# A change to a kernel

A Trainium2 kernel in raw Bass. Each change is traced through the code before it is run; then its result is given, and at the end why.

## The inputs

From the reference program:

~~~python
D_MODEL = 1024
BATCH = 1
SEQ = 2048
DEPTH = 1
MIX_WIDTH = D_MODEL
RET_WIDTH = MIX_WIDTH // 2
CONV_WIDTH = MIX_WIDTH - RET_WIDTH
RET_HEADS = 4
RET_HEAD_DIM = RET_WIDTH // RET_HEADS
CHUNK = 128
CONV_KERNEL = 31
MEM_LEN = 256
XATTN_HEADS = 4
XATTN_HEAD_DIM = D_MODEL // XATTN_HEADS
D_FF = 4 * D_MODEL
ROPE_THETA = 10000.0
EPS = 1e-6
IN_COLS = 4 * RET_WIDTH + 2 * CONV_WIDTH
kernel_name = "hybrid_retention_conformer_xattn_block"
_drawn_inputs = setup_inputs
def setup_inputs(seed: int = 0) -> dict:
    key = jax.random.key(seed)
    ks = jax.random.split(key, 24)
    f32 = jnp.float32
    def nrm(k, shape, scale):
        return jax.random.normal(k, shape, f32) * scale
    def gain(k, shape):
        return 1.0 + 0.05 * jax.random.normal(k, shape, f32)
    g0 = 1.0 - 2.0 ** (-5.0 - np.arange(RET_HEADS, dtype=np.float32))
    base_logit = jnp.asarray(np.log(g0) - np.log1p(-g0), f32)
    return {
        "x": jax.random.normal(ks[0], (BATCH, SEQ, D_MODEL), f32),
        "mem": jax.random.normal(ks[1], (BATCH, MEM_LEN, D_MODEL), f32),
        "positions": jnp.broadcast_to(jnp.arange(SEQ, dtype=jnp.int32), (BATCH, SEQ)),
        "mix_norm_w": gain(ks[2], (DEPTH, D_MODEL)),
        "w_in": nrm(ks[3], (DEPTH, D_MODEL, IN_COLS), D_MODEL ** -0.5),
        "ret_decay_f": base_logit[None] + 0.1 * jax.random.normal(ks[4], (DEPTH, RET_HEADS), f32),
        "ret_decay_b": base_logit[None] + 0.1 * jax.random.normal(ks[5], (DEPTH, RET_HEADS), f32),
        "ret_gn_w": gain(ks[6], (DEPTH, RET_WIDTH)),
        "ret_gn_b": nrm(ks[7], (DEPTH, RET_WIDTH), 0.02),
        "conv_w": nrm(ks[8], (DEPTH, CONV_KERNEL, 1, CONV_WIDTH), CONV_KERNEL ** -0.5),
        "conv_b": nrm(ks[9], (DEPTH, CONV_WIDTH), 0.02),
        "conv_ln_w": gain(ks[10], (DEPTH, CONV_WIDTH)),
        "conv_ln_b": nrm(ks[11], (DEPTH, CONV_WIDTH), 0.02),
        "w_out": nrm(ks[12], (DEPTH, MIX_WIDTH, D_MODEL), MIX_WIDTH ** -0.5),
        "xattn_norm_w": gain(ks[13], (DEPTH, D_MODEL)),
        "mem_norm_w": gain(ks[14], (DEPTH, D_MODEL)),
        "w_xq": nrm(ks[15], (DEPTH, D_MODEL, D_MODEL), D_MODEL ** -0.5),
        "w_xkv": nrm(ks[16], (DEPTH, D_MODEL, 2 * D_MODEL), D_MODEL ** -0.5),
        "w_xo": nrm(ks[17], (DEPTH, D_MODEL, D_MODEL), D_MODEL ** -0.5),
        "mlp_norm_w": gain(ks[18], (DEPTH, D_MODEL)),
        "w_ff1": nrm(ks[19], (DEPTH, D_MODEL, D_FF), D_MODEL ** -0.5),
        "w_ff2": nrm(ks[20], (DEPTH, D_FF, D_MODEL), D_FF ** -0.5),
        "final_norm_w": gain(ks[21], (D_MODEL,)),
    }
def setup_inputs(seed=0):
    import zlib
    import numpy as np
    out = dict(_drawn_inputs(seed))
    spreads = {}
    factors = {'ret_gn_w': 2.829,
     'ret_gn_b': 7.245,
     'conv_b': 3.812,
     'conv_ln_b': 6.903,
     'xattn_norm_w': 8.0,
     'mem_norm_w': 8.0,
     'mlp_norm_w': 6.601}
    for name, (base, spread) in spreads.items():
        noise = np.random.default_rng([zlib.crc32(name.encode()), seed]).standard_normal(out[name].shape)
        drawn = base * np.exp(spread * noise) if base else spread * noise
        out[name] = __import__('jax').numpy.asarray(drawn.astype(out[name].dtype))
    for name, factor in factors.items():
        out[name] = (out[name] * factor).astype(out[name].dtype)
    return out
~~~

## The kernel

This version passes the check below. Parts that the changes do not touch are left out, as marked.

~~~python
from contextlib import ExitStack
import numpy as np
import concourse.bass as bass
from concourse import mybir
F32 = mybir.dt.float32
F32R = mybir.dt.float32r
I32 = mybir.dt.int32
ALU = mybir.AluOpType
ACT = mybir.ActivationFunctionType
AX = mybir.AxisListType
P = 128
ROPE_THETA = 10000.0
# ... lines 13 to 15 left out
def build(nc, x, mem, positions, mix_norm_w, w_in, ret_decay_f, ret_decay_b, ret_gn_w, ret_gn_b,
          conv_w, conv_b, conv_ln_w, conv_ln_b, w_out, xattn_norm_w, mem_norm_w,
          w_xq, w_xkv, w_xo, mlp_norm_w, w_ff1, w_ff2, final_norm_w, rope_freq, out):
    S, D = x.shape[1], x.shape[2]
    M = mem.shape[1]
    KT = D // P
    NC = 512
    NS = S // NC
    HALF = S // 2
# ... lines 25 to 27 left out
    CT = CW // P
    TAPS = conv_w.shape[1]
    PAD = TAPS // 2
    HEADS = ret_decay_f.shape[1]
    HD = R // HEADS
    CH = S // P
    XH = 4
    XHD = D // XH
    FF = w_ff1.shape[2]
    FG = FF // D
    KSCALE = float(HD) ** -0.5
# ... lines 39 to 52 stand in the diff
    BP = len(SPLIT)
    PB = GP // 4
    G_HALF0 = HEADS * GP
    G_XO = NH * KT
    G_FF = G_XO + NH * KT
    G_PER_HALF = G_FF + FG * 2 * NH * KT
    J_HALF0 = HEADS * BP
# ... lines 60 to 66 left out
    proj_d = nc.dram_tensor("proj_d", [16, P, S], F32).ap()
    conv_d = nc.dram_tensor("conv_d", [CT, P, S], F32).ap()
    y_d = nc.dram_tensor("y_d", [KT, P, S], F32).ap()
    wqk_d = nc.dram_tensor("wqk_d", [XH, 2, P, KT, M], F32).ap()
    vwo_d = nc.dram_tensor("vwo_d", [2, KT, P, D], F32).ap()
    tab_d = nc.dram_tensor("tab_d", [2, P, S], F32).ap()
    es = ExitStack()
    with es:
        def sem(name):
            return es.enter_context(nc.semaphore(name))
        def alloc(stack, name, shape, dt):
            return stack.enter_context(nc.sbuf_tensor(name, shape, dt))
        ident = alloc(es, "ident", [P, P], F32)
        mean_mat = alloc(es, "mean_mat", [P, P], F32)
        sel = alloc(es, "sel", [P, P], F32)
        vec = alloc(es, "vec", [P, 60], F32)
        taps = alloc(es, "taps", [P, TAPS * CT], F32)
        cols = alloc(es, "cols", [P, 8], F32)
        eps, freq, half_pi, io_c = cols[:, 0:1], cols[:, 1:2], cols[:, 2:3], cols[:, 3:5]
        dec = alloc(es, "dec", [P, 2, HEADS], F32)
        lg = alloc(es, "lg", [P, 6, 2, HEADS], F32)
        zeta = alloc(es, "zeta", [P, 2, HEADS], F32)
        gch = alloc(es, "gch", [P, 2, HEADS], F32)
        junk = alloc(es, "junk", [P, 8], F32)
        mx, nb, sm, ri = (alloc(es, n, [P, 8], F32) for n in ("mx", "nb", "sm", "ri"))
        rt, rtx, nrt = (alloc(es, n, [P, 8], F32) for n in ("rt", "rtx", "nrt"))
        alloc(es, "to_4096", [P, 16], F32)
        with ExitStack() as over:
            wraw = alloc(over, "wraw", [P, 2, KT, P], F32)
        wrr = alloc(es, "wrr", [P, 2, KT, P], F32R)
        whi = alloc(es, "whi", [P, 2, KT, P], F32R)
        wlo = alloc(es, "wlo", [P, 2, KT, P], F32R)
        V_MIX, V_MEM, V_XN, V_MLP, V_FIN, V_CB, V_LNW, V_LNB, V_GNW, V_GNB = 0, 8, 16, 24, 32, 40, 44, 48, 52, 56
        ps = es.enter_context(nc.psum_tensor("ps", [P, 8, NC], F32))
        with ExitStack() as s1:
            xhi = alloc(s1, "xhi", [P, KT, NS, NC], F32R)
            xlo = alloc(s1, "xlo", [P, KT, NS, NC], F32R)
            mhi = alloc(s1, "mhi", [P, KT, M], F32R)
            mlo = alloc(s1, "mlo", [P, KT, M], F32R)
            with ExitStack() as s0:
                xt = alloc(s0, "xt", [P, 2, 4, D], F32)
                memt = alloc(s0, "memt", [P, 2, D], F32)
# ... lines 109 to 114 stand in the diff
            with ExitStack() as over:
                pos_i = alloc(over, "pos_i", [P, NC], I32)
# ... lines 117 to 124 stand in the diff
                return alloc(s2, name, list(shape), dt)
            qb_, qsb, vb, gb = (b2(n) for n in ("q_in", "q_sw", "v_in", "g_in"))
            q_rot_b, k_rot_b, q_f, q_b = (b2(n) for n in ("q_rot", "k_rot", "q_f", "q_b"))
            k_tok, v_tok, v_f, v_b = (b2(n, (P, CH, P)) for n in ("k_tok", "v_tok", "v_f", "v_b"))
            sT = b2("sT", (P, CH, P))
            io_t = sT[:, 0:3, :]
            y_b = b2("y_b", (P, NS, NC))
            st_f = b2("st_f", (P, CH, P))
            dmask = b2("dmask", (P, HEADS, P))
            xi_f, xi_b = b2("xi_f", (P, HEADS, P)), b2("xi_b", (P, HEADS, P))
            rec = b2("rec", (P, NC))
            st_b = b2("st_b", (P, CH, P))
            io_s = b2("io_s", (P, 2, P))
            cos_t, sin_t = b2("cos_t"), b2("sin_t")
            kb_, ksb = b2("k_in"), b2("k_sw")
            sg = b2("sg", (P, NS, NC))
            w1 = b2("w1", (P, 2, NC))
            cv = b2("cv", (P, CT, NC))
            cv_w = b2("cv_w", (P, 2, NC))
            cv_r = b2("cv_r", (P, NC))
        with ExitStack() as s3:
            def b3(name, shape, dt=F32, stack=s3):
                return alloc(stack, name, list(shape), dt)
            with ExitStack() as over:
                y_stage = b3("y_stage", (P, KT, NH, NC), F32, over)
            bhi, ahi, alo = (b3(n, (P, KT, NH, NC), F32R) for n in ("bhi", "ahi", "alo"))
            with ExitStack() as over:
                zfin = b3("zfin", (P, KT, NH, NC), F32, over)
            blo = b3("blo", (P, KT, NH, NC), F32R)
            res = b3("res", (P, KT, NH, NC))
            with ExitStack() as over:
                xs = b3("xs", (P, 2, 8, P), F32, over)
            wb = b3("wb", (P, 2, KT, P), F32R)
            rows = b3("rows", (P, 2, D))
            rstd = b3("rstd", (P, NH, NC))
            sq = b3("sq", (P, 2, NC))
            ssq = b3("ssq", (P, NH, NC))
            z = b3("z", (P, 2, NC))
            pr = sq[:, :, :].rearrange("p u (t m) -> p u t m", t=2)
            Y_ORDER = [4, 5, 6, 7, 0, 1, 2, 3]
            REGION = ((wrr, wb), (whi, wlo))
# ... lines 166 to 170 left out
        w_hi = sem("w_hi")
        w_ready = sem("w_ready")
        mm_done = sem("mm_done")
# ... lines 174 to 181 left out
        conv_step, acc_st = sem("conv_step"), sem("acc_st")
        st_st = [sem(f"st_st{n}") for n in range(NS)]
        kv_hi = sem("kv_hi")
        wt_hi, o_mm, m_mm = sem("wt_hi"), sem("o_mm"), sem("m_mm")
# ... lines 186 to 193 left out
        def wait_alone(eng, which, value):
            eng.wait_ge(which, value)
            eng.sem_inc(passed, 1)
# ... lines 197 to 206 left out
        tab_in, tab, tab_sin, tab_st = (sem(n) for n in ("tab_in", "tab", "tab_sin", "tab_st"))
        dec_in, iot, dec_dve, dec_act = (sem(n) for n in ("dec_in", "iot", "dec_dve", "dec_act"))
        l_tab, dpos, dlin, zero_st = sem("l_tab"), sem("dpos"), sem("dlin"), sem("zero_st")
        p_qs, p_ks, p_qf = sem("p_qs"), sem("p_ks"), sem("p_qf")
        r_q, r_k, q_rot, k_rot = sem("r_q"), sem("r_k"), sem("q_rotd"), sem("k_rotd")
        kt_mm, vt_mm, kt_ev, vt_ev = sem("kt_mm"), sem("vt_mm"), sem("kt_ev"), sem("vt_ev")
        v2 = sem("v2")
# ... lines 214 to 235 left out
        def _(sp):
            def load_weights(j, slot, src):
                sp.wait_ge(w_ready, j + 1)
                sp.dma_start(wraw[:, slot, :, :], src.rearrange("(k p) m -> p k m", p=P)).then_inc(w_full[slot], 16)
            def load_x(n):
                for t in range(4):
                    at = n * NC + t * P
                    sp.dma_start(xt[:, n % 2, t, :], x[0, at:at + P, :]).then_inc(x_in[n % 2][t], 16)
            load_x(0)
            def columns(slot, src):
                sp.dma_start(wraw[:, slot, :, :], src.rearrange("(k p) m -> p k m", p=P)).then_inc(w_full[slot], 16)
# ... lines 247 to 253 stand in the diff
                columns(1, w_xkv[0, :, bass.ds((KT + 2 * c) * P, P)])
            def proj_loads(c):
                split_of(c, "V0")
                columns(1, in_cols(c, "a"))
                split_of(c, "b")
                columns(0, w_xkv[0, :, bass.ds((KT + 2 * c + 1) * P, P)])
# ... lines 260 to 281 stand in the diff
            load_x(1)
            first_values(0)
            sp.dma_start(freq[:, :], rope_freq).then_inc(tab_in, 16)
            sp.dma_start(dec[:, 0, :], ret_decay_f[0:1, :].to_broadcast([P, HEADS])).then_inc(dec_in, 16)
            sp.dma_start(dec[:, 1, :], ret_decay_b[0:1, :].to_broadcast([P, HEADS])).then_inc(dec_in, 16)
            sp.wait_ge(xt_mm, KT)
# ... lines 288 to 291 left out
            with sp.Fori(1, HEADS) as c:
                sp.wait_ge(mm_done, GP * (c - 1) + GI["T1"] + 2)
                columns(0, in_cols(c, "b"))
                split_of(c - 1, "g")
# ... lines 296 to 298 left out
            def load_k(h):
                sp.dma_start(kb_[:, :], proj_d[4 + h]).then_inc(l_k, 16)
                sp.dma_start(ksb[0:H2, :], proj_d[4 + h, H2:P]).then_inc(l_ks, 16)
                sp.dma_start(ksb[H2:P, :], proj_d[4 + h, 0:H2]).then_inc(l_ks, 16)
# ... lines 303 to 307 left out
                sp.dma_start(qsb[H2:P, :], proj_d[h, 0:H2]).then_inc(l_qs, 16)
            def load_g(h):
                sp.dma_start(gb[:, :], proj_d[12 + h]).then_inc(l_g, 16)
            def load_conv(n):
                sp.dma_start(cv[:, :, :], conv_chunk(conv_d, n)).then_inc(c_in, 16)
            def conv_chunk(d, n):
# ... lines 314 to 327 stand in the diff
            load_g(0)
            for n in range(NS):
                sp.wait_ge(st_st[n], 1 + 16 * 4 * HEADS)
            leave_phase(sp)
            sp.wait_ge(phase, 5 * 1)
            load_conv(0)
# ... lines 334 to 336 left out
            load_k(1)
# ... lines 338 to 341 left out
            for h in range(HEADS):
# ... lines 343 to 345 left out
                if h + 2 < HEADS:
                    sp.wait_ge(k_rot, h + 2)
                    load_k(h + 2)
# ... lines 349 to 361 left out
                sp.dma_start(y_d[h, :, n * NC:S], y_b[:, n:NS, :].rearrange("p a b -> p (a b)")).then_inc(y_st, 16)
# ... lines 363 to 370 left out
            for h in range(2):
# ... lines 372 to 394 left out
                sp.wait_ge(w_ready, J + KT + 2)
                sp.wait_ge(xr_mm, 16 * h + 16)
                load_keys(0)
                sp.wait_ge(mm_done, G + G_XO)
# ... lines 399 to 406 left out
                for i in range(2, KT // 2):
                    for s in range(2):
                        sp.wait_ge(mm_done, G + G_XO + 4 * (i - 2) + (4 if i == 2 else 2 * s + 2))
                        load_values(i, s)
                sp.wait_ge(mm_done, G + G_XO + 12)
                with sp.Fori(0, FG) as g:
                    with sp.Fori(0, KT // 2) as i:
                        for s in range(2):
                            load_weights(J + J_FF + 16 * g + 2 * i + s, s,
                                         w_ff1[0, :, bass.ds((KT * g + 2 * i + s) * P, P)])
                    with sp.Fori(0, KT // 2) as i:
                        for s in range(2):
                            load_weights(J + J_FF + 16 * g + KT + 2 * i + s, s,
                                         w_ff2[0, bass.ds(g * D, D), bass.ds((2 * i + s) * P, P)])
        @block.gpsimd
        def _(pool):
# ... lines 423 to 433 left out
            pool.memset(junk[:, 2:3], 0.0).then_inc(w_ready, 2)
            def split_weights(j, full, slot, used, which=mm_done):
                pool.wait_ge(w_full[slot], full)
                if used is not None:
                    wait_alone(pool, which, used)
                pool.tensor_scalar(whi[:, slot, :, :], wraw[:, slot, :, :], 1.0, 0.0, ALU.mult, ALU.add).then_inc(w_hi, 1)
                pool.wait_ge(w_hi, j + 1)
                pool.tensor_tensor(wlo[:, slot, :, :], wraw[:, slot, :, :], whi[:, slot, :, :],
                                   ALU.subtract).then_inc(w_ready, 1)
            def proj_split(c, name, used, which=mm_done):
                split_weights(BP * c + SPLIT[name], 16 * FILLS * c + 16 * NTH[name] + 16, SLOT[name], used, which)
            def done(c, item):
                return GP * c + GI[item] + 1
# ... lines 447 to 451 left out
            proj_split(0, "b", None)
            pool.wait_ge(x_rc, 2)
            pool.tensor_scalar(memt[:, 1, :], memt[:, 1, :], rx[:, 17:18], None, ALU.mult).then_inc(x_high, 1)
            scale_x(1, 3)
            proj_split(0, "V0", None)
            scale_x(2, 4)
            scale_x(3, 5)
            def proj_splits(c):
# ... lines 460 to 472 stand in the diff
                proj_split(c, "V0", done(c - 1, "g3"))
                proj_splits(c)
            leave_phase(pool)
            def swapped_k(h):
                pool.wait_ge(l_ks, 32 * h + 32)
                pool.tensor_tensor(ksb[:, :], ksb[:, :], sin_t[:, :], ALU.mult).then_inc(p_ks, 1)
            def swapped_q(h):
                pool.wait_ge(l_qs, 32 * h + 32)
                pool.tensor_tensor(qsb[:, :], qsb[:, :], sin_t[:, :], ALU.mult).then_inc(p_qs, 1)
            def decayed_q(h):
                pool.wait_ge(q_rot, h + 1)
                if not isinstance(h, int) or h:
                    pool.wait_ge(y_mm, 4 * h)
                for dst, xi in ((q_f, xi_f), (q_b, xi_b)):
                    pool.tensor_tensor(dst[:, :].rearrange("p (c q) -> p c q", q=P),
                                       q_rot_b[:, :].rearrange("p (c q) -> p c q", q=P),
                                       xi[:, bass.ds(h, 1), :].to_broadcast([P, CH, P]), ALU.mult).then_inc(p_qf, 1)
# ... lines 490 to 493 left out
            def gated(h):
                for i in range(4):
                    pool.wait_ge(gate, 4 * h + i + 1)
                    pool.wait_ge(y_aff, 4 * h + i + 1)
                    dst = y_stage[:, HEADS - 1, i, :] if isinstance(h, int) and h == HEADS - 1 and i < NH else y_b[:, i, :]
# ... lines 499 to 503 left out
            pool.wait_ge(l_tab, 32)
            swapped_k(0)
            pool.wait_ge(mm_done, G_HALF0)
            pool.wait_ge(bank_free, G_HALF0 + G0)
# ... lines 508 to 518 left out
            pool.tensor_tensor(qsb[:, :], qsb[:, :], sin_t[:, :], ALU.mult).then_inc(p_qs, 1)
# ... lines 520 to 522 left out
            for s in range(2):
                split_weights(J_HALF0 + s, 16 * FILLS * HEADS + 16, s, G_HALF0)
# ... lines 525 to 557 left out
        def _(pe):
            def gemm(bank, slot, hi, lo, n, before=None, order=range(KT), block=None, whi=whi, wlo=wlo):
                o = ps[:, bank, 0:n]
                if block is not None:
                    pe.wait_ge(w_hi, block + 1)
                for k in order:
                    if before is not None:
                        before(k)
                    nc.tensor.matmul(o, whi[:, slot, k, :], hi(k), start=(k == order[0]), stop=False)
                    nc.tensor.matmul(o, whi[:, slot, k, :], lo(k), start=False, stop=False)
                if block is not None:
                    pe.wait_ge(w_ready, block + 3)
                for k in order:
                    last = nc.tensor.matmul(o, wlo[:, slot, k, :], hi(k), start=False, stop=(k == order[-1]))
                last.then_inc(mm_done, 1)
# ... lines 573 to 577 left out
            pe.transpose(ps[:, 5, 0:TAPS * CT], trow[0:TAPS * CT, :],
                         ident[0:TAPS * CT, 0:TAPS * CT]).then_inc(vec_mm, 1)
# ... lines 580 to 597 left out
            def flat(w, slot):
                return w[:, slot, :, :].rearrange("p k m -> p (k m)")
            def projections(c):
                def bank_taken(g):
                    if not isinstance(c, int) or g >= 4:
                        pe.wait_ge(proj_free[g % 4], PB * c + g // 4)
                def columns(name, n):
                    g = GI[f"{name}{n}"]
                    bank_taken(g)
                    gemm(g % 4, SLOT[name], lambda k: xhi[:, k, n, :], lambda k: xlo[:, k, n, :], NC,
                         block=BP * c + SPLIT[name] if n == 0 else None)
                def memory(name):
                    g = GI[name]
                    bank_taken(g)
                    gemm(g % 4, SLOT[name], lambda k: mhi[:, k, :], lambda k: mlo[:, k, :], M, block=BP * c + SPLIT[name])
# ... lines 613 to 629 stand in the diff
                    pe.wait_ge(w_full[slot], 16 * FILLS * c + 16 * NTH[f"Q{r}"] + 16)
                    for half in range(2):
                        bank_taken(g + half)
                        for k in range(4):
                            tr = pe.transpose(ps[:, (g + half) % 4, k * P:(k + 1) * P], wraw[:, slot, 4 * half + k, :], ident[:, :])
                        tr.then_inc(mm_done, 1)
                def keys_in(r):
                    slot, first, last = SLOT[f"Q{r}"], r == 0, r == 1
                    bank_left(pe, c, f"T{r}", 1)
                    bank_left(pe, c, f"K{r}")
                    kh, kl = khl[:, r, 0, :], khl[:, r, 1, :]
                    for k in range(KT):
                        if r == 0 and k % 2 == 0:
                            pe.wait_ge(pre_lo, 1 + 8 * c + k // 2 + 1)
                        high, low = (flat(w, slot)[:, k * P:(k + 1) * P] for w in (whi, wlo))
                        o = ps[:, 4 + k // 2, (k % 2) * M:(k % 2 + 1) * M]
                        nc.tensor.matmul(o, high, kh, start=first and k % 2 == 0, stop=False)
                        nc.tensor.matmul(o, high, kl, start=False, stop=False)
                        mm = nc.tensor.matmul(o, low, kh, start=False, stop=last and k % 2 == 1)
                    mm.then_inc(m_mm, 1)
                for item in ORDER:
                    kind, n = item[0], int(item[1])
                    if isinstance(c, int):
                        if item == "b0":
                            turn_x(0, 0, 2)
                            pe.wait_ge(xt_free, KT)
                        elif item == "b1":
# ... lines 657 to 664 left out
                    elif kind == "O":
# ... lines 666 to 670 left out
                    else:
                        columns(kind, n)
# ... lines 673 to 676 left out
            def key_tokens(h):
                pe.wait_ge(k_rot, h + 1)
                for i in range(4):
                    for c in range(4):
                        cc = 4 * i + c
                        last = pe.transpose(ps[:, 4 + i, c * P:(c + 1) * P], k_rot_b[:, cc * P:(cc + 1) * P], ident[:, :])
                    last.then_inc(kt_mm, 1)
            def value_tokens(h):
                pe.wait_ge(l_v, 16 * h + 16)
                for i in range(4):
                    pe.wait_ge(kt_ev, 4 * h + i + 1)
                    for c in range(4):
                        cc = 4 * i + c
                        last = pe.transpose(ps[:, 4 + i, c * P:(c + 1) * P], vb[:, cc * P:(cc + 1) * P], ident[:, :])
                    last.then_inc(vt_mm, 1)
            def core(h):
                pe.wait_ge(v2, 2 * h + 1)
# ... lines 694 to 696 left out
                for i in range(4):
                    for c in range(4):
                        cc = 4 * i + c
                        last = pe.matmul(ps[:, i, c * P:(c + 1) * P], k_tok[:, cc, :], v_f[:, cc, :], start=True, stop=True)
                    last.then_inc(kvf_mm, 1)
                pe.wait_ge(v2, 2 * h + 2)
                if not isinstance(h, int) or h:
                    pe.wait_ge(y_mul, 1 + 4 * h)
                for i in reversed(range(4)):
                    for c in range(4):
                        cc = 4 * i + c
                        last = pe.matmul(ps[:, 4 + i, c * P:(c + 1) * P], k_tok[:, cc, :], v_b[:, cc, :], start=True, stop=True)
                    last.then_inc(kvb_mm, 1)
                pe.wait_ge(q_rot, h + 1)
                pe.wait_ge(f_scan, 15 * h + 15)
                for i in range(4):
                    for c in range(4):
                        cc = 4 * i + c
                        last = pe.matmul(ps[:, i, c * P:(c + 1) * P], k_rot_b[:, cc * P:(cc + 1) * P],
                                         q_rot_b[:, cc * P:(cc + 1) * P], start=True, stop=True)
                    last.then_inc(s_mm, 1)
                pe.wait_ge(b_scan, 15 * h + 15)
                pe.wait_ge(p_qf, 2 * h + 2)
                for i in range(4):
                    pe.wait_ge(s_ev, 4 * h + i + 1)
                    for c in range(4):
# ... lines 723 to 726 left out
                        last = pe.matmul(o, st_b[:, cc, :], q_b[:, cc * P:(cc + 1) * P], start=False, stop=True)
                    last.then_inc(y_mm, 1)
# ... lines 729 to 731 left out
            def norms(h):
                pe.wait_ge(c_in, 16 * h + 16)
                pe.wait_ge(cen, 4 * h + 4)
                for c in range(CT):
                    last = pe.matmul(ps[:, 1, :], mean_mat[:, :], cv[:, c, :], start=(c == 0), stop=(c == CT - 1))
                last.then_inc(c_me, 1)
# ... lines 738 to 766 left out
            for h in range(2):
# ... lines 768 to 799 left out
                def scores(U):
                    hh, u = U // 4, U % 4
                    n = u // 2
                    high, low = (w[:, :, :, :].rearrange("p s k m -> p (s k m)") for w in REGION[hh % 2])
# ... lines 804 to 810 left out
                    for t in range(2):
                        o = ps[:, 4 + U % 2, t * M:(t + 1) * M]
                        tt = 2 * (u % 2) + t
                        for k in range(KT):
# ... lines 815 to 819 left out
                            last = pe.matmul(o, b, high[:, k * M:(k + 1) * M], start=False, stop=(k == KT - 1))
                    last.then_inc(sc_mm, 1)
                def turn_probs(U):
                    pe.wait_ge(p_nrm, 2 * (16 * h + U) + 2)
                    pe.wait_ge(pt_lo, 16 * h + U + 1)
                    for m in range(2):
                        for t in range(2):
                            last = pe.transpose(ps[:, 6 + U % 2, (2 * m + t) * P:(2 * m + t + 1) * P],
                                                pr[:, U % 2, t, m * P:(m + 1) * P], ident[:, :])
                    last.then_inc(pt_mm, 1)
                def token_sums():
                    pe.wait_ge(ss_done, 2 + Q_PER_HALF * h + 16)
                    pe.wait_ge(xr_cp, 16 * h + 16)
                    for n in range(NH):
                        for t in range(4):
                            last = pe.matmul(ps[:, 7, 4 * n + t:4 * n + t + 1], ssq[:, n, t * P:(t + 1) * P],
                                             mean_mat[:, 0:1], start=True, stop=True)
                    last.then_inc(n_mm, 2)
# ... lines 838 to 842 left out
                def out_product(i, idx):
# ... lines 844 to 847 left out
                    high, low = REGION[i % 2]
                    gemm(idx, s, lambda k: ahi[:, k, n, :], lambda k: alo[:, k, n, :], NC,
                         (lambda k: pe.wait_ge(pt_lo, 16 * h + 4 * (k // 2) + 4 + 2 * n)) if i == 0 and s == 0 else None,
                         whi=high, wlo=low)
# ... lines 852 to 881 left out
                for n in range(NH):
                    pe.wait_ge(zf, 16 * h + (16 if h == 0 else 8 * n + 8))
                    for t in range(4):
# ... lines 885 to 887 left out
                        for k in range(KT):
                            last = pe.transpose(ps[:, 4 + 2 * (t % 2) + k // 4, (k % 4) * P:(k % 4 + 1) * P],
                                                zfin[:, k, n, t * P:(t + 1) * P], ident[:, :])
                            if k % 4 == 3:
                                last.then_inc(f_tr, 1)
# ... lines 893 to 898 left out
        def _(act):
# ... lines 900 to 906 left out
            act.dma_start(trow[0:TAPS * CT, :], conv_w.rearrange("a t b (c p) -> (a t b c) p", p=P)).then_inc(vec_in, 16)
# ... lines 908 to 910 left out
            def square(src, to, done):
                if done >= 2:
                    act.wait_ge(x_sq, done - 1)
                act.activation(sqj[:, done % 2, :], src, ACT.Square, accum_out=ssx[:, to:to + 1]).then_inc(x_sq, 1)
# ... lines 915 to 918 left out
            def root(first, last, count):
                act.wait_ge(x_sq, count)
                act.activation(rx[:, first:last], ssx[:, first:last], ACT.Sqrt, bias=eps[:, :], scale=1.0 / D).then_inc(x_rt, 1)
# ... lines 922 to 947 left out
            with act.Fori(0, HEADS) as c:
                def evacuated(name, n):
                    g = GI[f"{name}{n}"]
                    act.wait_ge(mm_done, GP * c + g + 1)
                    return ps[:, g % 4, :], proj_free[g % 4]
                def store(name, tile, *chunks):
                    for n in chunks:
                        if name == "q":
                            bank_left(act, c, f"a{n}")
                        else:
                            act.wait_ge(st_st[n], 1 + 64 * c + 16 * "qkvg".index(name))
                        src, left = evacuated(name, n)
                        act.activation(st[:, n, :], src, ACT.Copy).then_inc(left, 1)
                        bank_left(act, c, f"{name}{n}")
                        act.dma_start(proj_d[tile + c, :, n * NC:(n + 1) * NC], st[:, n, :]).then_inc(st_st[n], 16)
                def gate(n):
                    act.wait_ge(st_st[n], 1 + 64 * c)
                    src, left = evacuated("b", n)
                    act.activation(st[:, n, :], src, ACT.Sigmoid).then_inc(left, 1)
                def high(name, dst):
                    g = GI[name]
                    act.wait_ge(mm_done, GP * c + g + 1)
                    act.activation(dst, ps[:, g % 4, 0:M], ACT.Copy).then_inc(kv_hi, 1)
                def query_high(r):
                    slot, g = SLOT[f"Q{r}"], GI[f"T{r}"]
                    for half in range(2):
                        act.wait_ge(mm_done, GP * c + g + half + 1)
                        act.activation(whi[:, slot, 4 * half:4 * half + 4, :].rearrange("p k m -> p (k m)"),
                                       ps[:, (g + half) % 4, :], ACT.Copy).then_inc(wt_hi, 1)
# ... lines 977 to 986 left out
                def made(first):
                    for m in range(first, first + 2):
                        made_high(m)
                    for m in range(first, first + 2):
                        made_store(m)
                act.wait_ge(tab_st, 1 + 32 * c)
                wait_alone(act, m_mm, 1 + 2 * c)
                act.dma_start(pos_i[:, :], positions[0:1, bass.ds(c * NC, NC)].to_broadcast([P, NC])).then_inc(tab_in, 16)
                gate(0)
                gate(1)
                wait_alone(act, o_mm, 1 + 2 * c)
                high("V0", vhl[:, 0, 0, :])
                gate(2)
                gate(3)
                act.wait_ge(tab, 9 * c + 9)
                act.activation(ang[:, :], ang[:, :], ACT.Sin).then_inc(tab_sin, 1)
                act.activation(turns[:, :], turns[:, :], ACT.Sin, bias=half_pi[:, :], scale=-1.0).then_inc(tab_sin, 1)
                act.wait_ge(tab_sin, 2 * c + 2)
# ... lines 1005 to 1034 stand in the diff
                for d, xi in ((0, xi_f), (1, xi_b)):
                    s = lg[:, 5, d, h:h + 1]
                    act.activation(xi[:, h, :], io_s[:, d, :], ACT.Exp, scale=s).then_inc(dec_act, 1)
                    act.activation(zeta[:, d, h:h + 1], io_c[:, d:d + 1], ACT.Exp, scale=s).then_inc(dec_act, 1)
            act.activation(gch[:, :, :], lg[:, 5], ACT.Exp, scale=float(P)).then_inc(dec_act, 1)
            def key_evac(h):
# ... lines 1041 to 1049 left out
            def weighted_values(h):
                act.wait_ge(vt_ev, 4 * h + 4)
                if not isinstance(h, int) or h:
                    wait_alone(act, kvb_mm, 4 * h)
                act.activation(v_f[:, :, :], v_tok[:, :, :], ACT.Copy, scale=zeta[:, 0, bass.ds(h, 1)]).then_inc(v2, 1)
                act.activation(v_b[:, :, :], v_tok[:, :, :], ACT.Copy, scale=zeta[:, 1, bass.ds(h, 1)]).then_inc(v2, 1)
            def affine(h):
                for i in range(4):
                    wait_alone(act, y_mul, 1 + 4 * h + i + 1)
                    act.activation(y_b[:, i, :], y_b[:, i, :], ACT.Identity, bias=vec[:, bass.ds(V_GNB + h, 1)],
                                   scale=vec[:, bass.ds(V_GNW + h, 1)]).then_inc(y_aff, 1)
# ... lines 1061 to 1069 left out
            def spreads(h):
                if not isinstance(h, int) or h:
# ... lines 1072 to 1138 left out
            for h in range(2):
                G = G_HALF0 + G_PER_HALF * h
                H = H_PER_HALF * h
                Q = Q_PER_HALF * h
                def residual(i, u, hb, qb, norm, order=S_FIRST, half=None):
                    for idx, (s, n) in enumerate(order):
# ... lines 1145 to 1149 left out
                        act.activation(bhi[:, 2 * i + s, n, :], res[:, 2 * i + s, n, :], ACT.Copy,
                                       scale=vec[:, bass.ds(norm + 2 * i + s, 1)]).then_inc(hi_done, 1)
# ... lines 1152 to 1191 left out
                if h == 0:
                    act.wait_ge(mm_done, G + G_FF + 32 * (FG - 1) + 16)
                    for k in Y_ORDER:
                        act.dma_start(y_stage[:, k, :, :].rearrange("p a b -> p (a b)"), y_d[k, :, HALF:S]).then_inc(y_in[k], 16)
# ... lines 1196 to 1202 left out
                if h == 0:
                    act.wait_ge(mm_done, G + G_PER_HALF)
# ... lines 1205 to 1222 left out
        def _(dve):
# ... lines 1224 to 1230 left out
            dve.tensor_copy(taps[:, :], ps[:, 5, 0:TAPS * CT]).then_inc(vec_ok, 1)
# ... lines 1232 to 1257 left out
            dve.memset(upad[:, 0:PAD], 0.0).then_inc(pad_ok, 1)
            dve.memset(upad[:, PAD + S:], 0.0).then_inc(pad_ok, 1)
# ... lines 1260 to 1273 left out
            with dve.Fori(0, HEADS) as c:
                def gated(n):
                    g = GI[f"a{n}"]
                    bank_left(dve, c, f"b{n}")
                    dve.wait_ge(mm_done, GP * c + g + 1)
                    dve.tensor_tensor(upad[:, PAD + n * NC:PAD + (n + 1) * NC], ps[:, g % 4, :], st[:, n, :],
                                      ALU.mult).then_inc(proj_free[g % 4], 1)
                def low(name, order, hl):
                    g = GI[name]
                    dve.wait_ge(kv_hi, 4 * c + order + 1)
                    dve.tensor_tensor(hl[:, 1, :], ps[:, g % 4, 0:M], hl[:, 0, :], ALU.subtract).then_inc(proj_free[g % 4], 1)
                def query_low(r):
                    slot, g = SLOT[f"Q{r}"], GI[f"T{r}"]
                    for half in range(2):
                        cut = slice(4 * half, 4 * half + 4)
                        dve.wait_ge(wt_hi, 4 * c + 2 * r + half + 1)
                        dve.tensor_tensor(wlo[:, slot, cut, :].rearrange("p k m -> p (k m)"), ps[:, (g + half) % 4, :],
                                          whi[:, slot, cut, :].rearrange("p k m -> p (k m)"), ALU.subtract).then_inc(proj_free[(g + half) % 4], 1)
                def made_low(m):
                    dve.wait_ge(pre_hi, 8 * c + m + 1)
                    dve.tensor_tensor(pst[:, m % 2, 1, :], ps[:, 4 + m % 4, :], pst[:, m % 2, 0, :], ALU.subtract).then_inc(pre_lo, 1)
                def tap(t):
                    src = upad[:, t:t + S]
                    dve.wait_ge(conv_step, 1 + TAPS * c + t)
                    if t == 0:
                        dve.wait_ge(acc_st, 1 + 16 * c)
                        ins = dve.tensor_scalar(acc[:, :], src, taps[:, bass.ds(c, 1)], vec[:, bass.ds(V_CB + c, 1)],
                                                ALU.mult, ALU.add)
                    else:
                        ins = dve.scalar_tensor_tensor(out=acc[:, :], in0=src, scalar=taps[:, bass.ds(CT * t + c, 1)],
                                                       in1=acc[:, :], op0=ALU.mult, op1=ALU.add)
                    ins.then_inc(conv_step, 1)
# ... lines 1306 to 1308 left out
                dve.wait_ge(conv_step, 1 + TAPS * c)
                low("V0", 0, vhl[:, 0])
# ... lines 1311 to 1321 left out
                gated(0)
                gated(1)
                low("V1", 1, vhl[:, 1])
                gated(2)
                gated(3)
                bank_left(dve, c, "a3")
# ... lines 1328 to 1346 stand in the diff
            dve.sem_inc(bank_free, G_HALF0 + G0)
            leave_phase(dve)
            def decay_masks():
                dve.wait_ge(iot, 5)
                dve.tensor_scalar(io_t[:, 1, :], io_t[:, 0, :], 0.0, None, ALU.max).then_inc(dpos, 1)
# ... lines 1352 to 1357 left out
                                                  in1=dmask[:, h, :], op0=ALU.mult, op1=ALU.add), 11 + h)
                dve.wait_ge(dec_act, 2 + 4 * HEADS + 1)
                step(dve.tensor_scalar(zeta[:, :, :], zeta[:, :, :], KSCALE, None, ALU.mult), 11 + HEADS)
            def rotate_k(h):
                dve.wait_ge(l_k, 16 * h + 16)
                dve.tensor_tensor(kb_[:, :], kb_[:, :], cos_t[:, :], ALU.mult).then_inc(r_k, 1)
                dve.wait_ge(r_k, h + 1)
                dve.wait_ge(p_ks, h + 1)
                dve.tensor_tensor(k_rot_b[:, :], kb_[:, :], ksb[:, :], ALU.add).then_inc(k_rot, 1)
            def rotate_q(h):
                dve.wait_ge(l_q, 16 * h + 16)
                dve.tensor_tensor(qb_[:, :], qb_[:, :], cos_t[:, :], ALU.mult).then_inc(r_q, 1)
                dve.wait_ge(r_q, h + 1)
                dve.wait_ge(p_qs, h + 1)
                dve.tensor_tensor(q_rot_b[:, :], qb_[:, :], qsb[:, :], ALU.add).then_inc(q_rot, 1)
            def scans(h):
                dve.wait_ge(y_mm, 4 * h)
                for c in range(CH - 1):
# ... lines 1376 to 1378 left out
                    dve.scalar_tensor_tensor(out=st_f[:, c + 1, :], in0=st_f[:, c, :], scalar=gch[:, 0, bass.ds(h, 1)],
                                             in1=ps[:, c // 4, (c % 4) * P:(c % 4 + 1) * P],
                                             op0=ALU.mult, op1=ALU.add).then_inc(f_scan, 1)
                for m in range(CH - 1):
# ... lines 1383 to 1386 left out
                    dve.scalar_tensor_tensor(out=st_b[:, c - 1, :], in0=st_b[:, c, :], scalar=gch[:, 1, bass.ds(h, 1)],
# ... lines 1388 to 1417 left out
            dve.wait_ge(l_tab, 32)
# ... lines 1419 to 1452 left out
            for h in range(2):
                G = G_HALF0 + G_PER_HALF * h
                H = H_PER_HALF * h
                Q = Q_PER_HALF * h
                def residual(i, g, hb, qb, norm, order=S_FIRST, half=None):
                    for idx, (s, n) in enumerate(order):
                        e = 4 * i + idx
                        m = 2 * i + s
                        dve.wait_ge(mm_done, g + e + 1)
# ... lines 1462 to 1523 left out
                def hidden(g):
                    with dve.Fori(0, KT // 2) as i:
                        for s in range(2):
                            for n in range(NH):
                                e = 4 * i + 2 * s + n
                                gg = G + G_FF + 32 * g + e
                                dve.wait_ge(mm_done, gg + 1)
# ... lines 1531 to 1537 left out
                def add_hidden(g, squares):
                    with dve.Fori(0, KT // 2) as i:
                        for s in range(2):
                            for n in range(NH):
# ... lines 1542 to 1544 left out
                                dve.wait_ge(mm_done, gg + 1)
# ... lines 1546 to 1596 left out
~~~

## The check

Each version is built for the chip and then run in the instruction-level simulator with its race detector on. The run must end, and the outputs must be finite and agree with the reference within bounds. A version can fail by a data race, a semaphore race, a deadlock, NaN or inf, wrong values, a read of memory that it has not written, or a refusal by the build. The simulator fills memory that was never written with NaN and refuses most reads of bytes that still belong to an earlier tile. The race detector takes semaphore waits and drains, with what follows from them, as order. Queue order serves between TensorE's matmuls and transposes, except in the row-tile case below; on another engine it does not order a compute instruction's write after an earlier compute instruction's read, whatever the distance. It also counts as data races, when nothing orders them, two engines on one PSUM bank and 32-partition quadrant, reads included; two matmuls from different row tiles of one tiling mode into one bank and quadrant; and two Pool instructions in which different Q7 cores both read or both write the same 16 partitions, the cores being counted from each operand's start partition. A wait on an engine's compute instruction covers its earlier compute instructions. Most reads of SBUF or PSUM bytes last written under another tensor's name are refused, padding included.

## Change 1, to the kernel above

~~~diff
--- before.py
+++ after.py
@@ -39,14 +39,14 @@
     XSCALE = float(XHD) ** -0.5
     assert HD == P and CT == HEADS == XH == NS == 4 and KT == 8 and NH == 2 and M == 2 * P and TAPS == 31
     COL = {"q": 0, "k": 4, "v": 8, "g": 12, "a": 16, "b": 20}
-    ORDER = ["b0", "b1", "V0", "b2", "b3", "a0", "a1", "V1", "a2", "a3", "q0", "q1", "K0", "q2", "q3",
-             "k0", "K1", "k1", "k2", "O0", "k3", "v0", "O1", "v1", "T0", "v2", "M0", "v3",
-             "g0", "T1", "g1", "M1", "g2", "g3"]
+    ORDER = ["b0", "b1", "V0", "b2", "b3", "a0", "a1", "V1", "a2", "a3", "q0", "q1", "O0", "q2", "q3",
+             "k0", "k1", "O1", "k2", "k3", "v0", "v1", "K0", "T0", "v2", "M0", "v3",
+             "g0", "g1", "K1", "T1", "g2", "M1", "g3"]
     GI, GP = {}, 0
     for item in ORDER:
         GI[item] = GP
         GP += {"O": 0, "M": 0, "T": 2}.get(item[0], 1)
-    SLOT = {"b": 0, "V0": 1, "a": 1, "V1": 0, "q": 0, "K0": 1, "k": 1, "K1": 0, "O0": 0, "v": 0, "O1": 1, "Q0": 1, "g": 1, "Q1": 0}
+    SLOT = {"b": 0, "V0": 1, "a": 1, "V1": 0, "q": 0, "O0": 1, "k": 1, "O1": 0, "v": 0, "K0": 1, "Q0": 1, "g": 1, "K1": 0, "Q1": 0}
     NTH = {name: [m for m in SLOT if SLOT[m] == s].index(name) for name, s in SLOT.items()}
     FILLS = 7
     SPLIT = {name: i for i, name in enumerate(m for m in SLOT if m[0] != "Q")}
@@ -109,6 +109,9 @@
                 vrow, trow = alloc(s0, "vrow", [P, P], F32), alloc(s0, "trow", [P, P], F32)
                 sqj = alloc(s0, "sqj", [P, 2, D], F32)
                 ssx, rx = alloc(s0, "ssx", [P, 18], F32), alloc(s0, "rx", [P, 18], F32)
+            upad = alloc(s1, "upad", [P, S + 2 * PAD + 2], F32)
+            acc = alloc(s1, "acc", [P, S], F32)
+            alloc(s1, "k_room", [P, 2528], F32)
             vhl = alloc(s1, "vhl", [P, 2, 2, M], F32R)
             with ExitStack() as over:
                 khl = alloc(over, "khl", [P, 2, 2, M], F32R)
@@ -117,8 +120,6 @@
             ang = alloc(s1, "ang", [P, NC], F32)
             turns = alloc(s1, "turns", [P, NC], F32)
             pst = alloc(s1, "pst", [P, 2, 2, NC], F32R)
-            upad = alloc(s1, "upad", [P, S + 2 * PAD + 2], F32)
-            acc = alloc(s1, "acc", [P, S], F32)
             st = alloc(s1, "st", [P, NS, NC], F32)
         with ExitStack() as s2:
             def b2(name, shape=(P, S), dt=F32):
@@ -247,7 +248,7 @@
             def rows_of(slot, src):
                 sp.dma_start(wraw[:, slot, :, :].rearrange("p k m -> p (k m)"), src).then_inc(w_full[slot], 16)
             def split_of(c, name):
-                sp.wait_ge(w_ready, BP * c + SPLIT[name] + 3)
+                wait_alone(sp, w_ready, BP * c + SPLIT[name] + 3)
             def in_cols(c, name):
                 return w_in[0, :, bass.ds((c + COL[name]) * P, P)]
             def first_values(c):
@@ -260,22 +261,22 @@
                 split_of(c, "V1")
                 columns(0, in_cols(c, "q"))
                 split_of(c, "a")
+                rows_of(1, w_xo[0, bass.ds(2 * c * P, P), :])
+                split_of(c, "O0")
+                columns(1, in_cols(c, "k"))
+                split_of(c, "q")
+                rows_of(0, w_xo[0, bass.ds((2 * c + 1) * P, P), :])
+                split_of(c, "O1")
+                columns(0, in_cols(c, "v"))
+                split_of(c, "k")
                 columns(1, w_xkv[0, :, bass.ds(2 * c * P, P)])
                 split_of(c, "K0")
-                columns(1, in_cols(c, "k"))
-                split_of(c, "q")
+                columns(1, w_xq[0, :, bass.ds(2 * c * P, P)])
+                split_of(c, "v")
                 columns(0, w_xkv[0, :, bass.ds((2 * c + 1) * P, P)])
-                split_of(c, "K1")
-                rows_of(0, w_xo[0, bass.ds(2 * c * P, P), :])
-                split_of(c, "O0")
-                columns(0, in_cols(c, "v"))
-                split_of(c, "k")
-                rows_of(1, w_xo[0, bass.ds((2 * c + 1) * P, P), :])
-                split_of(c, "O1")
-                columns(1, w_xq[0, :, bass.ds(2 * c * P, P)])
                 sp.wait_ge(mm_done, GP * c + GI["T0"] + 2)
                 columns(1, in_cols(c, "g"))
-                split_of(c, "v")
+                split_of(c, "K1")
                 columns(0, w_xq[0, :, bass.ds((2 * c + 1) * P, P)])
             columns(0, in_cols(0, "b"))
             sp.dma_start(memt[:, :, :], mem.rearrange("b (s p) d -> p (b s) d", p=P)).then_inc(mem_in, 16)
@@ -314,14 +315,16 @@
                 return d[:, :, n * NC:(n + 1) * NC].rearrange("c p n -> p c n")
             sp.wait_ge(tab_st, 1 + 32 * HEADS)
             sp.wait_ge(m_mm, 1 + 2 * HEADS)
+            sp.wait_ge(acc_st, 1 + 16 * HEADS)
+            sp.wait_ge(tab_st, 1 + 32 * HEADS)
+            for n in range(NS):
+                sp.wait_ge(st_st[n], 1 + 16 * 4)
+            sp.dma_start(sin_t[:, :], tab_d[0]).then_inc(l_tab, 16)
+            load_k(0)
+            sp.wait_ge(mm_done, GP * (HEADS - 1) + GI["K1"] + 1)
+            sp.dma_start(cos_t[:, :], tab_d[1]).then_inc(l_tab, 16)
             for s in range(2):
                 sp.wait_ge(pre_st[s], 1 + 16 * 4 * HEADS)
-            sp.wait_ge(acc_st, 1 + 16 * HEADS)
-            sp.dma_start(sin_t[:, :], tab_d[0]).then_inc(l_tab, 16)
-            sp.dma_start(cos_t[:, :], tab_d[1]).then_inc(l_tab, 16)
-            for n in range(NS):
-                sp.wait_ge(st_st[n], 1 + 16 * 4)
-            load_k(0)
             sp.wait_ge(mm_done, G_HALF0)
             load_v(0)
             load_q(0)
@@ -460,13 +463,13 @@
                 proj_split(c, "a", done(c, "V0"))
                 proj_split(c, "V1", done(c, "b3"))
                 proj_split(c, "q", done(c, "V1"))
-                proj_split(c, "K0", done(c, "a3"))
-                proj_split(c, "k", done(c, "K0"))
-                proj_split(c, "K1", done(c, "q3"))
-                proj_split(c, "O0", done(c, "K1"))
-                proj_split(c, "v", 1 + 2 * c + 1, o_mm)
-                proj_split(c, "O1", done(c, "k3"))
+                proj_split(c, "O0", done(c, "a3"))
+                proj_split(c, "k", 1 + 2 * c + 1, o_mm)
+                proj_split(c, "O1", done(c, "q3"))
+                proj_split(c, "v", 1 + 2 * c + 2, o_mm)
+                proj_split(c, "K0", done(c, "k3"))
                 proj_split(c, "g", 1 + 2 * c + 1, m_mm)
+                proj_split(c, "K1", done(c, "v3"))
             proj_splits(0)
             with pool.Fori(1, HEADS) as c:
                 proj_split(c, "b", 1 + 2 * c, m_mm)
@@ -613,17 +616,20 @@
                 def values_out(r):
                     slot, first, last = SLOT[f"O{r}"], r == 0, r == 1
                     bank_left(pe, c, f"V{r}")
-                    pe.wait_ge(w_ready, BP * c + SPLIT[f"O{r}"] + 3)
+                    pe.wait_ge(w_hi, BP * c + SPLIT[f"O{r}"] + 1)
                     if r == 0:
                         pe.wait_ge(pre_lo, 1 + 8 * c)
                     for m in range(2):
                         vh, vl = (vhl[:, r, part, m * P:(m + 1) * P] for part in range(2))
                         for o in range(2):
-                            bank = ps[:, 4 + 2 * m + o, :]
-                            high, low = (flat(w, slot)[:, o * NC:(o + 1) * NC] for w in (whi, wlo))
-                            nc.tensor.matmul(bank, vh, high, start=first, stop=False)
-                            nc.tensor.matmul(bank, vh, low, start=False, stop=False)
-                            mm = nc.tensor.matmul(bank, vl, high, start=False, stop=last)
+                            high = flat(whi, slot)[:, o * NC:(o + 1) * NC]
+                            nc.tensor.matmul(ps[:, 4 + 2 * m + o, :], vh, high, start=first, stop=False)
+                            nc.tensor.matmul(ps[:, 4 + 2 * m + o, :], vl, high, start=False, stop=False)
+                    pe.wait_ge(w_ready, BP * c + SPLIT[f"O{r}"] + 3)
+                    for m in range(2):
+                        for o in range(2):
+                            mm = nc.tensor.matmul(ps[:, 4 + 2 * m + o, :], vhl[:, r, 0, m * P:(m + 1) * P],
+                                                  flat(wlo, slot)[:, o * NC:(o + 1) * NC], start=False, stop=last)
                     mm.then_inc(o_mm, 1)
                 def query_rows(r):
                     slot, g = SLOT[f"Q{r}"], GI[f"T{r}"]
@@ -1005,30 +1011,28 @@
                 act.dma_start(tab_d[0, :, bass.ds(c * NC, NC)], ang[:, :]).then_inc(tab_st, 16)
                 act.dma_start(tab_d[1, :, bass.ds(c * NC, NC)], turns[:, :]).then_inc(tab_st, 16)
                 high("V1", vhl[:, 1, 0, :])
-                store("q", 0, 0, 1)
+                store("q", 0, 0, 1, 2, 3)
+                store("k", 4, 0, 1)
+                wait_alone(act, o_mm, 1 + 2 * c + 2)
+                made(0)
+                store("k", 4, 2)
+                made(2)
+                store("k", 4, 3)
+                store("v", 8, 0, 1)
                 wait_alone(act, tab_st, 1 + 32 * c + 32)
                 high("K0", khl[:, 0, 0, :])
-                store("q", 0, 2, 3)
-                store("k", 4, 0)
+                query_high(0)
+                store("v", 8, 2, 3)
+                store("g", 12, 0, 1)
                 high("K1", khl[:, 1, 0, :])
-                store("k", 4, 1, 2, 3)
-                store("v", 8, 0)
-                wait_alone(act, o_mm, 1 + 2 * c + 2)
-                made(0)
-                store("v", 8, 1)
-                query_high(0)
-                made(2)
-                store("v", 8, 2, 3)
-                store("g", 12, 0)
                 query_high(1)
-                store("g", 12, 1)
+                act.wait_ge(conv_step, 1 + TAPS * c + TAPS)
+                act.dma_start(conv_d[c], acc[:, :]).then_inc(acc_st, 16)
+                store("g", 12, 2)
                 wait_alone(act, m_mm, 1 + 2 * c + 2)
                 made(4)
-                store("g", 12, 2)
                 made(6)
                 store("g", 12, 3)
-                act.wait_ge(conv_step, 1 + TAPS * c + TAPS)
-                act.dma_start(conv_d[c], acc[:, :]).then_inc(acc_st, 16)
             leave_phase(act)
             act.wait_ge(iot, 5)
             for h in range(HEADS):
@@ -1328,19 +1332,17 @@
                 def taps_of(first, last):
                     for t in range(first, last):
                         tap(t)
-                taps_of(0, 5)
-                low("K0", 2, khl[:, 0])
-                taps_of(5, 11)
-                low("K1", 3, khl[:, 1])
-                taps_of(11, 22)
+                taps_of(0, 16)
                 made_low(0)
                 made_low(1)
-                tap(22)
+                taps_of(16, 18)
+                made_low(2)
+                made_low(3)
+                taps_of(18, 24)
+                low("K0", 2, khl[:, 0])
                 query_low(0)
-                made_low(2)
-                tap(23)
-                made_low(3)
                 taps_of(24, TAPS)
+                low("K1", 3, khl[:, 1])
                 query_low(1)
                 for m in range(4, 8):
                     made_low(m)
~~~

### Trace

1. Hunks in order.
   - `ORDER`, `SLOT`: O0/O1 move ahead of K0/K1; `GI`, `NTH`, `SPLIT` follow.
   - SBUF: `upad`, `acc` move before `vhl`; a filler `k_room` is added.
   - `split_of` uses `wait_alone`.
   - Loads on `sp` are reordered over `wraw` slots 0/1.
   - `sin_t`, `load_k(0)` and `cos_t` loads move earlier, before the `pre_st` waits.
   - Pool splits are reordered with new `used` waits.
   - `values_out` starts on `w_hi` and does the `wlo` part later (banks 4-7).
   - ACT and DVE bodies are reordered (`st`, `khl`, `pst`, `acc`).

2. Counts. New `GI`: b0 0, b1 1, V0 2, b2 3, b3 4, a0 5, a1 6, V1 7, a2 8, a3 9, q0 10, q1 11, q2 12, q3 13, k0 14, k1 15, k2 16, k3 17, v0 18, v1 19, K0 20, T0 21-22, v2 23, v3 24, g0 25, g1 26, K1 27, T1 28-29, g2 30, g3 31. GP stays 32. Slot 0 holds b, V1, q, O1, v, K1, Q1; slot 1 holds V0, a, O0, k, K0, Q0, g: seven each, matching `FILLS = 7`. `SPLIT` runs b, V0, a, V1, q, O0, k, O1, v, K0, g, K1, and Pool issues exactly this order, so `w_hi` index j agrees with each block.

3. Does `sp` fill the slots in `NTH` order? Slot 1: a, O0, k, K0, Q0, g. Slot 0: V1, q, O1, v, K1, Q1. Both agree. Each refill follows the split of the previous occupant, or, for Q0, `GI["T0"] + 2`, since PE reads `wraw` there. Q1 is followed by the T1 wait of the next trip. Two fills of one slot never share `w_full[slot]` in flight.

4. Does each Pool split wait for the last reader of `whi`/`wlo`? O0 waits a3; k waits `o_mm` 1+2c+1 (O0); O1 waits q3; v waits `o_mm` 1+2c+2; K0 waits k3; g waits `m_mm` 1+2c+1, past M0, which read Q0; K1 waits v3; next b waits `m_mm` 1+2c, meaning the earlier M1; V0 waits g3. `query_high(0)` overwrites K0's slot after T0's `mm_done`, later in PE order than K0. `query_high(1)` likewise follows K1. All are covered.

5. `values_out`. The first pass computes vh·high and vl·high into banks 4-7, with start only on the first matmul of each bank at r=0. After `w_ready` comes vh·low. The three products match the old ones. For c=0, `w_hi` must reach 6 for O0, the sixth split. Banks 4-7 see no other writer between O0 and O1, as q2, q3, k0, k1 use banks 0-3. O0 waits `pre_lo` 1+8c, so the earlier trip's eight evacuations are over. At c=0 the x transposes preceded it; b3 consumed their evacuated pieces, though those evacuation lines are left out.

6. Can PE, ACT and DVE deadlock? By hand, any trip:
   - q0 (bank 2) needs a1 freed, q1 (bank 3) needs V1 freed: ACT reaches `high("V1")` before its stores, as before.
   - k2 (bank 0) needs q2, k3 needs q3: stored before `made(0)`. The `o_mm` wait before `made(0)` needs O1, which precedes k2 on PE.
   - `made(0)` needs DVE `made_low(0)`, `made_low(1)` after taps 0-15; taps need only `conv_step` and `acc_st`. `made(2)` meets `made_low(2)`, `made_low(3)` after taps 16, 17.
   - K0 (bank 0) needs k2 freed; T0 (banks 1, 2) needs k3, v0 freed: all stored before ACT's `high("K0")`. v2 (bank 3) needs v1, stored before too.
   - M0 needs DVE `low("K0")`, `query_low(0)` and `pre_lo` for m 0-3; DVE does those without any later ACT step.
   - v3 needs K0 freed, g0 and g1 need the T0 halves; K1 (bank 3) needs v2; T1 needs v3, g0; g2 needs g1. ACT stores v2, v3, g0, g1 before `high("K1")`.
   - M1 needs `low("K1")`, `query_low(1)`, both after tap 30. ACT's `conv_step` wait is met by tap 30, ahead of any DVE wait on a later ACT step. g3 needs K1 freed. `made(4)` waits `m_mm`, then meets `made_low(4..7)`.
   No cycle closes.

7. Is `proj_free` ambiguous where ACT and DVE share a bank's semaphore? Item g is issued only once the count is 8c + g//4, so the next increment in that bank can only be g's own. Bank 0 runs b0, b3, a2, q2, k2, K0, v3, T1 in strict turn.

8. `kv_hi` order on ACT is V0, V1, K0, K1, matching DVE's 0, 1, 2, 3. `wt_hi` order is T0 halves then T1 halves, matching 4c+2r+half+1.

9. New addresses, counted from the start of s1. `mlo` ends at 147456. `upad` 147456-155776, `acc` to 163968, `k_room` to 174080, `vhl` to 178176, `khl` (over `pos_i`/`ang`, `turns`) to 182272, `pst` to 190464, `st` to 198656. s2: `cos_t` 140288-148480, `sin_t` to 156672, `kb_` to 164864, `ksb` to 173056, ending at `cv_r` 199680. The old maximum was also s2's 199680, so the total does not grow.

10. Early loads against those bytes. `sin_t` covers `upad` and the start of `acc`; `kb_` covers `acc` and `k_room`; `ksb` covers only `k_room`. The wait `acc_st` 1+16*HEADS means the last `acc` store landed, after the last tap, hence the last `upad` read. `cos_t` covers `mlo` and 1 KiB of `upad`; `mlo` is last read by K1 of c=3, waited by `mm_done` at `GI["K1"] + 1`, and already implied by `m_mm` 1+2*HEADS. `pst` and `st` are untouched by these loads, so the later `pre_st` wait suffices before the phase is left. `load_k(0)` reads c=0's k rows; `st_st[n]` at 1+64 covers them, and `tab_d` is covered by `tab_st`.

11. Startup overlap with `xt` (147456-180224). The pad memsets now hit slot 0 (k=0 columns of t=0 and t=2) instead of the same places in slot 1. Slot 1 last held chunk 3, slot 0 chunk 2. PE matmuls complete in program order, so a wait good for chunk 3 covers chunk 2; the wait line itself is left out. `vhl` and `pos_i` move from slot 0 to slot 1, so they now need ACT to follow chunk 3's transposes. The ACT loop body is common to all c, so the x evacuations must come before it, but those lines are not shown. `st` now lies over `sqj`, `ssx`, `rx`, whose uses feed the same transposes.

12. `khl` against tables: `high("K0")` follows `tab_st` 1+32c+32, and the next `pos_i` load follows `m_mm` 1+2c. `vhl` rewriting follows `o_mm` 1+2c. `sg` now lies over `vhl` and `khl`; ACT waited on `o_mm` and `m_mm` for both.

13. Weighing. Slots, counters, banks and moved operands all close on printed waits. The riskiest new access is the early `sin_t`/`kb_`/`ksb` load over `upad` and `acc`, closed by `sp.wait_ge(acc_st, 1 + 16 * HEADS)` and the room of `k_room`. What remains open is the startup reuse of `xt` slot 1 by `vhl` and `pos_i`, a possible data race only if the unseen ACT prologue does not cover chunk 3. The forecast is a pass.

Verdict before the run: it passes the check (chance of passing: 80 in 100).

### Result

The version failed with a data race.

~~~text
RaceCondition: Single-core race (core 0)
WRITE(k_rot) without proper synchronization with prior op READ(xhi) which is PE instruction #3184, but this WRITE is only synchronized with PE instructions through #3162.
Prior Instruction I-3283 :  PE Matmult out=[dt.float32@ps_set+1536:[[4096, 128], [1, 512]]] in=[dt.float32r@xhi_set+11776:[[16384, 128], [1, 512]], dt.float32r@wlo_set+1664:[[2048, 128], [1, 128]]] start_tensor_calc=False stop_tensor_calc=False tile_size=(128, 128) tile_position=(0, 0) 
Current Instruction I-11374 : DVE TensorTensor wait:S[p_ks]>=1 out=[dt.float32@k_rot_set:[[2048, 128], [1, 2048]]] in=[dt.float32@k_in_set:[[2048, 128], [1, 2048]], dt.float32@k_sw_set:[[2048, 128], [1, 2048]]] op=AluOpType.add  update:S[k_rotd]++1
~~~

## Trying a fix

The message sets the DVE add of `rotate_k(0)`, which writes `k_rot`, against PE #3184, a read of `xhi`, with DVE ordered only through PE #3162. Offset 11776 is k=5, n=3; `wlo` offset 1664 is slot 1, k=5; PSUM offset 1536 is bank 3. That is the 22nd of the 24 matmuls of c=3's `g3`, so #3162 is the end of M1, known through `m_mm`. `k_rot` spans bytes 40960-49152, inside `xhi`. Formerly ACT issued the `acc` store after `store("g", 12, 3)`, so `acc_st` also vouched for `g3`. The change moves that store ahead of `g2`, and `load_k(0)` no longer follows `g3` at all. DVE needs its own wait on `mm_done` before phase-two writes. Placed there, the early loads and Pool's `swapped_k(0)` keep their overlap; their destinations avoid `xhi`.

~~~diff
--- before.py
+++ after.py
@@ -1419,4 +1419,5 @@
                     dve.tensor_tensor(alo[:, k, :, :], y_stage[:, k, :, :], ahi[:, k, :, :], ALU.subtract).then_inc(ysp_lo, 1)
             dve.wait_ge(l_tab, 32)
+            dve.wait_ge(mm_done, G_HALF0)
             rotate_k(0)
             decay_masks()
~~~

`G_HALF0` is HEADS * 32 = 128, reached by the last matmul of `g3`, so every DVE write after the line follows all reads of `xhi` and `xlo`. PE gets there without phase-two work from DVE, and `low("K1")` has already freed the bank, so no cycle forms. Pool waits for the same count and ACT has seen `g3`. The remaining risk is another order that the late `acc_st` used to carry in left-out lines, or the startup reuse. No space changes. Chance of passing: 83 in 100.

The patched version passed the check.

The run confirms the cure: with DVE waiting for `g3`, no race or deadlock is reported; on a chip the patched version was not run. The wait stands before the whole rotation, so it also holds back the multiply of `kb_` by `cos_t`, which writes no byte of `xhi`. That possible overlap with `g3` is given up, while the reordering and the early loads stay. No other printed place needs mending.

## Why change 1 failed

A write over bytes that another engine reads needs a wait that reaches that engine's last read; of other engines' work, a load's completion carries only what its issuing queue had waited for. Before the change, ACT issued the last `conv_d` store after `store("g", 12, 3)`, so the `acc_st` wait ahead of `load_k(0)` also ordered the add of `rotate_k(0)` after `g3`. The Trainium skill's architecture page calls unsynchronised concurrent access to the same memory a real hazard, so a chip is exposed; whether the write would ever beat `g3` there was not run.

The trace in hindsight. Step 10 is incomplete. It treats `acc_st` 1+16*HEADS only as proof that the convolution store and the taps are done, and checks only the bytes that the early loads themselves read and write (the destinations being `sin_t`, `cos_t`, `kb_`, `ksb`). It assumed that the computation released by those loads touches nothing still in use. No step visited `rotate_k(0)` and the destination of its add, or asked what the old place of the `conv_d` store had guaranteed, though the printed allocation order and waits were enough to settle both.

Step 13 is false where it says that the moved operands all close on printed waits: it named the `sin_t`/`kb_`/`ksb` loads over `upad` and `acc` as the riskiest access and left only the startup reuse of `xt` open, while the write of `k_rot` had lost its order after `g3`. The startup suspicion is not what the message reports, and the patched version shows no such race in this check.

To carry over. When a load is issued earlier or a store that others wait on is moved, follow the released consumers to their own destinations as well, and recompute the last event of each engine that each remaining wait proves; here `acc_st` had stood for g3 only because of where its store was issued.
